# A change to a kernel

A Trainium2 kernel in Tile. Each change is traced through the code before it is run; then its result is given, and at the end why.

## The inputs

From the reference program:

~~~python
D_MODEL = 1024
BATCH = 1
SEQ = 2048
DEPTH = 1
CHUNK = 64
N_MIXERS = 3
PLE_DIM = 256
D_FF = 4 * D_MODEL
NORM_EPS = 1e-6
SSM_GROUP = 16
SSM_GROUPS = D_MODEL // SSM_GROUP
SSM_STATE = 64
DT_MIN = 1e-3
DT_MAX = 1e-1
CONV_WIDTH = 3
FOX_HEAD_DIM = 64
FOX_HEADS = D_MODEL // FOX_HEAD_DIM
Q_BLOCK = 128
N_SSM_LAYERS = len(range(0, DEPTH, N_MIXERS))
N_CONV_LAYERS = len(range(1, DEPTH, N_MIXERS))
N_FOX_LAYERS = len(range(2, DEPTH, N_MIXERS))
kernel_name = "interleaved_s5_shortconv_fox_trunk"
_drawn_inputs = setup_inputs
def setup_inputs(seed: int = 0) -> dict:
    key = jax.random.key(seed)
    ks = jax.random.split(key, 26)
    f32 = jnp.float32
    nrm = lambda k, shape, s: jax.random.normal(k, shape, f32) * s
    gain = lambda k, shape: 1.0 + 0.05 * jax.random.normal(k, shape, f32)
    ns, nc, nf = N_SSM_LAYERS, N_CONV_LAYERS, N_FOX_LAYERS
    G, P, H = SSM_GROUPS, SSM_STATE, SSM_GROUP
    lam_im_init = jnp.broadcast_to(jnp.arange(P, dtype=f32) * math.pi, (ns, G, P))
    return {
        "x": nrm(ks[0], (BATCH, SEQ, D_MODEL), 1.0),
        "p": nrm(ks[1], (DEPTH, BATCH, SEQ, PLE_DIM), 1.0),
        "norm_mix": gain(ks[2], (DEPTH, D_MODEL)),
        "norm_ffn": gain(ks[3], (DEPTH, D_MODEL)),
        "norm_ple": gain(ks[4], (DEPTH, D_MODEL)),
        "norm_final": gain(ks[5], (D_MODEL,)),
        "ssm_lam_re": -0.5 + 0.01 * jax.random.normal(ks[6], (ns, G, P), f32),
        "ssm_lam_im": lam_im_init + 0.01 * jax.random.normal(ks[7], (ns, G, P), f32),
        "ssm_log_dt": jax.random.uniform(ks[8], (ns, G), f32, math.log(DT_MIN), math.log(DT_MAX)),
        "ssm_b_re": nrm(ks[9], (ns, G, P, H), (2 * H) ** -0.5),
        "ssm_b_im": nrm(ks[10], (ns, G, P, H), (2 * H) ** -0.5),
        "ssm_c_re": nrm(ks[11], (ns, G, H, P), (2 * P) ** -0.5),
        "ssm_c_im": nrm(ks[12], (ns, G, H, P), (2 * P) ** -0.5),
        "ssm_d": nrm(ks[13], (ns, D_MODEL), 1.0),
        "ssm_w_glu": nrm(ks[14], (ns, D_MODEL, 2 * D_MODEL), D_MODEL ** -0.5),
        "conv_w_in": nrm(ks[15], (nc, D_MODEL, 3 * D_MODEL), D_MODEL ** -0.5),
        "conv_w": nrm(ks[16], (nc, CONV_WIDTH, D_MODEL), CONV_WIDTH ** -0.5),
        "conv_w_out": nrm(ks[17], (nc, D_MODEL, D_MODEL), D_MODEL ** -0.5),
        "fox_w_in": nrm(ks[18], (nf, D_MODEL, 3 * D_MODEL + FOX_HEADS), D_MODEL ** -0.5),
        "fox_b_f": 3.0 + 0.5 * jax.random.normal(ks[19], (nf, FOX_HEADS), f32),
        "fox_w_out": nrm(ks[20], (nf, D_MODEL, D_MODEL), D_MODEL ** -0.5),
        "mlp_w1": nrm(ks[21], (DEPTH, D_MODEL, D_FF), D_MODEL ** -0.5),
        "mlp_w2": nrm(ks[22], (DEPTH, D_FF, D_MODEL), D_FF ** -0.5),
        "ple_w": nrm(ks[23], (DEPTH, PLE_DIM, D_MODEL), PLE_DIM ** -0.5),
        "ple_gate_w": nrm(ks[24], (DEPTH, D_MODEL, D_MODEL), D_MODEL ** -0.5),
    }
def setup_inputs(seed=0):
    import zlib
    import numpy as np
    out = dict(_drawn_inputs(seed))
    spreads = {}
    factors = {'norm_mix': 2.73,
     'norm_ple': 26.102,
     'ssm_lam_re': 64.0,
     'ssm_log_dt': 2.669,
     'ssm_b_re': 10.042,
     'ssm_b_im': 9.838,
     'ssm_c_re': 3.74,
     'ssm_c_im': 10.011}
    for name, (base, spread) in spreads.items():
        noise = np.random.default_rng([zlib.crc32(name.encode()), seed]).standard_normal(out[name].shape)
        drawn = base * np.exp(spread * noise) if base else spread * noise
        out[name] = __import__('jax').numpy.asarray(drawn.astype(out[name].dtype))
    for name, factor in factors.items():
        out[name] = (out[name] * factor).astype(out[name].dtype)
    return out
~~~

## The kernel

This version passes the check below. Parts that the changes do not touch are left out, as marked.

~~~python
import math
from contextlib import ExitStack
import concourse.bass as bass
import concourse.tile as tile
from concourse import mybir
from concourse.masks import make_identity
from concourse._compat import with_exitstack
F32 = mybir.dt.float32
F32R = mybir.dt.float32r
I32 = mybir.dt.int32
AF = mybir.ActivationFunctionType
ALU = mybir.AluOpType
PSUM = bass.MemoryType.PSUM
DRAM = bass.MemoryType.DRAM
P = 128
L = 2048
D = 1024
G = 64
H = 16
S = 64
T = 8
C = 128
HALF = T * C
KT = D // P
DFF = 4 * D
PLE = 256
# ... lines 27 to 33 stand in the diff
    ctx: ExitStack,
    tc: tile.TileContext,
    x: bass.AP,
    p: bass.AP,
    norm_mix: bass.AP,
    norm_ffn: bass.AP,
    norm_ple: bass.AP,
# ... lines 41 to 45 left out
    b_im: bass.AP,
    c_re: bass.AP,
    c_im: bass.AP,
    d_skip: bass.AP,
    w_glu: bass.AP,
    w1: bass.AP,
    w2: bass.AP,
# ... lines 53 to 65 stand in the diff
    def tt(o, a, b, op):
        return dve.tensor_tensor(out=o, in0=a, in1=b, op=op)
    def mul(o, a, b):
        return tt(o, a, b, ALU.mult)
    def add(o, a, b):
        return tt(o, a, b, ALU.add)
    def sub(o, a, b):
        return tt(o, a, b, ALU.subtract)
    def ts(o, a, s1, op0, s2=None, op1=None):
        if s2 is None:
            return dve.tensor_scalar(out=o, in0=a, scalar1=s1, scalar2=None, op0=op0)
        return dve.tensor_scalar(out=o, in0=a, scalar1=s1, scalar2=s2, op0=op0, op1=op1)
    def stt(o, a, s, b, op0, op1):
        return dve.scalar_tensor_tensor(out=o, in0=a, scalar=s, in1=b, op0=op0, op1=op1)
    def f32(ap):
        return ap.bitcast(F32)
    const = ctx.enter_context(tc.tile_pool(name="const", bufs=1))
    small = ctx.enter_context(tc.tile_pool(name="small", bufs=2))
# ... lines 84 to 90 stand in the diff
    v_d = dram.tile([NOCT, P, 8 * P], F32, name="v_d")
    k_d = dram.tile([G, H, 15 * H], F32, name="k_d")
    y_d = dram.tile([KT, P, T, C], F32, name="y_d")
    pp_d = dram.tile([2, T, P, D], F32, name="pp_d")
    ident = const.tile([P, P], F32, name="ident")
    make_identity(nc, ident)
    al = const.tile([P, 8, NOCT, 2, 2, 4], F32, name="al")
    carry = const.tile([P, 2, 32], F32, name="carry")
    dve.memset(carry, 0.0)
    g_ffn = const.tile([P, KT], F32, name="g_ffn")
    g_ple = const.tile([P, KT], F32, name="g_ple")
    def rstd_steps(ss, n, name, res):
        v = small.tile([P, T], F32, tag="rs_v", name=f"v_{name}")[:, :n]
        ts(v, ss, 1.0 / D, ALU.mult, EPS, ALU.add)
        yield
        h = small.tile([P, T], I32, tag="rs_h", name=f"h_{name}")[:, :n]
        ts(h, v.bitcast(I32), 1, ALU.logical_shift_right)
        yield
        hf = small.tile([P, T], F32, tag="rs_f", name=f"hf_{name}")[:, :n]
        dve.tensor_copy(out=hf, in_=h)
        yield
        yi = small.tile([P, T], I32, tag="rs_i", name=f"yi_{name}")[:, :n]
        ts(yi, hf, -1.0, ALU.mult, 1597463007.0, ALU.add)
        yield
        y = yi.bitcast(F32)
        for k in range(3):
            q = small.tile([P, T], F32, tag="rs_q", name=f"q{k}_{name}")[:, :n]
            mul(q, y, y)
            yield
            stt(q, q, -0.5, v, ALU.mult, ALU.mult)
            yield
            y2 = small.tile([P, T], F32, tag=f"rs_y{k}", name=f"y{k}_{name}", bufs=4 if k == 2 else 2)[:, :n]
            if k == 2:
                res.append(y2)
            stt(y2, q, 1.5, y, ALU.add, ALU.mult)
            yield
            y = y2
    def rstd_of(ss, n, name):
        res = []
        for _ in rstd_steps(ss, n, name, res):
# ... lines 131 to 133 left out
        tiles = []
# ... lines 135 to 140 left out
    def stat_squares(hb, tiles, ss=None):
# ... lines 142 to 151 left out
    s5 = ExitStack()
    par = s5.enter_context(tc.tile_pool(name="par", bufs=1, side="right"))
    tmp = ExitStack()
    pr0 = tmp.enter_context(tc.tile_pool(name="pr0", bufs=1, side="right"))
    ldt = pr0.tile([P, G], F32, name="ldt")
    sp.dma_start(out=ldt, in_=log_dt[0].partition_broadcast(P))
    lamn = pr0.tile([G, 2, 2, S], F32, name="lamn")
    for d in range(2):
        sp.dma_start(out=lamn[:, 0, d], in_=lam_re[0])
        sp.dma_start(out=lamn[:, 1, d], in_=lam_im[0])
    bn = [pr0.tile([G, S, H], F32, name=f"bn{i}") for i in range(2)]
    cn = [pr0.tile([G, H, S], F32, name=f"cn{i}") for i in range(2)]
    gmix = pr0.tile([G, H], F32, name="gmix")
    sp.dma_start(out=gmix, in_=norm_mix[0].rearrange("(g h) -> g h", h=H))
    for i, b in enumerate((b_re, b_im)):
        sp.dma_start(out=bn[i], in_=b[0])
        pool.tensor_tensor(out=bn[i], in0=bn[i], in1=gmix[:].unsqueeze(1).broadcast_to([G, S, H]), op=ALU.mult)
    for i, c in enumerate((c_re, c_im)):
        sp.dma_start(out=cn[i], in_=c[0])
    dn = pr0.tile([H, 2, 4, 32], F32, name="dn")
    pool.memset(dn, 0.0)
    sp.dma_start(out=dn[:, 0, :, 0:H], in_=d_skip[0].rearrange("(j q h) -> j q h", q=4, h=H))
    sp.dma_start(out=dn[:, 1, :, 0:H], in_=norm_mix[0].rearrange("(j q h) -> j q h", q=4, h=H))
    gn = pr0.tile([KT, 2, P], F32, name="gn")
    sp.dma_start(out=gn[:, 0], in_=norm_ffn[0].rearrange("(k q) -> k q", q=P))
    sp.dma_start(out=gn[:, 1], in_=norm_ple[0].rearrange("(k q) -> k q", q=P))
    xs0 = stat_loads(0)
    sgn = pr0.tile([P, 1], F32, name="sgn")
    pool.memset(sgn[0:S], 1.0)
    pool.memset(sgn[S:P], -1.0)
    zpad = pr0.tile([P, KT, 7 * H], F32, name="zpad")
    pool.memset(zpad, 0.0)
    sp.dma_start(
        out=k_d[:].rearrange("(a b) h r -> (b h) a r", b=8)[:, :, 0:7 * H], in_=zpad)
    def ptile(name, shape=(P, G), dt=F32):
        return pr0.tile(list(shape), dt, name=name)
    startup = ExitStack()
    startup.enter_context(tc.manual_schedule(engines={mybir.EngineType.Activation}))
    tpl = ps_tp.tile([P, 2, G], F32, tag="tp", name="tp_lam")
    for i in range(2):
        pe.transpose(out=tpl[:, i], in_=lamn[:, i].rearrange("g d s -> g (d s)"),
                     identity=ident[0:G, 0:G])
    lam = ptile("lam", (P, 2, G))
    act.copy(lam, tpl)
    lr, li = lam[:, 0], lam[:, 1]
    z1 = par.tile([P, G + 1, H], F32, name="z1")
# ... lines 198 to 212 stand in the diff
    for hh in range(2):
        hs = slice(hh * 8, hh * 8 + 8)
        act.activation(y1[:, :, hs], turned(c_of[0], c_of[1], hh, "c1", ps_s5, "s5"), AF.Copy, scale=sgn[:, 0:1])
        act.activation(y2[:, :, hs], turned(c_of[1], c_of[0], hh, "c2", ps_s5, "s5"), AF.Copy, scale=-1.0)
    LOG2E = 1.4426950408889634
    LN2_HI = 0.693145751953125
    LN2_LO = 1.4286067653301404e-06
    def exp_of(o, a, name):
# ... lines 221 to 223 left out
        ts(t, xc, LOG2E, ALU.mult, MAGIC + 127.0, ALU.add)
# ... lines 225 to 227 left out
        stt(r, n, -LN2_HI, xc, ALU.mult, ALU.add)
        stt(r, n, -LN2_LO, r, ALU.mult, ALU.add)
        q = ptile(f"q_{name}")
        ts(q, r, 1.0 / 5040, ALU.mult)
        for k in range(6, 0, -1):
            stt(q, q, 1.0 / math.factorial(k), r, ALU.add, ALU.mult)
        e = ptile(f"e_{name}", dt=I32)
        ts(e, t[:].bitcast(I32), 0x1FF, ALU.bitwise_and, 23, ALU.logical_shift_left)
        stt(o, q, 1.0, e[:].bitcast(F32), ALU.add, ALU.mult)
# ... lines 237 to 239 left out
    mul(th, li, dt)
    la = ptile("la")
    mul(la, lr, dt)
# ... lines 243 to 245 left out
    ts(t_sc, th, 2.0 / math.pi, ALU.mult, MAGIC, ALU.add)
# ... lines 247 to 249 left out
    stt(r_sc, n_sc, -1.5703125, th, ALU.mult, ALU.add)
    stt(r_sc, n_sc, -4.837512969970703e-4, r_sc, ALU.mult, ALU.add)
    stt(r_sc, n_sc, -7.549789948768648e-8, r_sc, ALU.mult, ALU.add)
    z_sc = ptile("z_sc")
    mul(z_sc, r_sc, r_sc)
    sn = ptile("sn")
    ts(sn, z_sc, -1.9515295891e-4, ALU.mult, 8.3321608736e-3, ALU.add)
# ... lines 257 to 285 left out
    pw_r = par.tile([P, 9, G], F32, name="pw_r")
    pw_i = par.tile([P, 9, G], F32, name="pw_i")
# ... lines 288 to 321 left out
    for i, (cc, dst) in enumerate(((c1, zm), (c2, zt))):
        for hh in range(2):
# ... lines 324 to 327 left out
    tps = ps_tp.tile([P, 64], F32, tag="tp", name="tp_small")
# ... lines 329 to 342 left out
    dg = par.tile([P, H, H], F32, name="dg")
    mul(dg, dl[:].unsqueeze(2).broadcast_to([P, H, H]), mask16[:].unsqueeze(1).broadcast_to([P, H, H]))
    stat_squares(0, xs0[8:12], ss0)
    act.activation(z2[0:S], z1[S:P, 0:G], AF.Copy, scale=-1.0)
    act.activation(z2[S:P], z1[0:S, 0:G], AF.Copy)
    stat_squares(0, xs0[12:], ss0)
    for lo, n in ((1, 1), (2, 2), (4, 4)):
        q1 = pr0.tile([P, 4, G], F32, tag="q1", name=f"q1_{lo}", bufs=2)[:, :n]
        q2 = pr0.tile([P, 4, G], F32, tag="q2", name=f"q2_{lo}", bufs=2)[:, :n]
        q3 = pr0.tile([P, 4, G], F32, tag="q3", name=f"q3_{lo}", bufs=2)[:, :n]
        q4 = pr0.tile([P, 4, G], F32, tag="q4", name=f"q4_{lo}", bufs=2)[:, :n]
        ar, ai = pw_r[:, 1:n + 1], pw_i[:, 1:n + 1]
        br = pw_r[:, lo:lo + 1].broadcast_to([P, n, G])
        bi = pw_i[:, lo:lo + 1].broadcast_to([P, n, G])
        mul(q1, ar, br)
        mul(q2, ai, bi)
        mul(q3, ar, bi)
        mul(q4, ai, br)
        sub(pw_r[:, lo + 1:lo + 1 + n], q1, q2)
        add(pw_i[:, lo + 1:lo + 1 + n], q3, q4)
    def pair(k, kind, r):
        return al[:, k, :, kind, r]
    sq = [small.tile([P, NOCT, 4], F32, name=f"sq{i}", bufs=1) for i in range(2)]
    for e in range(2):
        ls = slice(e * S, e * S + S)
        pr = pw_r[ls, 8].rearrange("p (o i e) -> p e o i", e=2, i=4)[:, e]
        pi = pw_i[ls, 8].rearrange("p (o i e) -> p e o i", e=2, i=4)[:, e]
        pool.tensor_copy(out=pair(0, 0, 0)[ls], in_=pr)
        pool.tensor_copy(out=pair(0, 1, 0)[ls], in_=pi)
    for k in range(8):
        r, i_ = pair(k, 0, 0), pair(k, 1, 0)
        pool.tensor_copy(out=pair(k, 0, 1), in_=r)
        pool.tensor_scalar(out=pair(k, 1, 1), in0=i_, scalar1=-1.0, scalar2=None, op0=ALU.mult)
        if k < 7:
            pool.tensor_tensor(out=sq[0], in0=r, in1=r, op=ALU.mult)
            pool.tensor_tensor(out=sq[1], in0=i_, in1=i_, op=ALU.mult)
            pool.tensor_tensor(out=pair(k + 1, 0, 0), in0=sq[0], in1=sq[1], op=ALU.subtract)
            pool.tensor_tensor(out=sq[0], in0=r, in1=i_, op=ALU.mult)
            pool.tensor_scalar(out=pair(k + 1, 1, 0), in0=sq[0], scalar1=2.0, scalar2=None, op0=ALU.mult)
    startup.close()
    tmp.close()
    beside = []
    def tick(n=None):
# ... lines 386 to 393 stand in the diff
            self.g0, self.nm = 8 * o, f"{hb}_{o}"
        def tile(self, name, shape, tag=None):
            tag = tag or name
            if self.hb == 0 and tag in SHARED:
                return wp.tile(list(shape), F32, tag="w", name=f"{name}_{self.nm}")
            return self.sb.tile(list(shape), F32, tag=tag, name=f"{name}_{self.nm}", bufs=self.nb.get(tag, 1))
        def load(self):
            self.xl = self.tile("xl", (P, T, P))
            sp.dma_start(out=self.xl, in_=xv[self.hb, :, :, self.o * P:(self.o + 1) * P])
        def norm(self):
            o, xl = self.o, self.xl
            self.xn = self.tile("xn", (P, 8, T, H))
            for t in range(T):
                act.activation(self.xn[:, :, t], xl[:, t].rearrange("p (g h) -> p g h", h=H), AF.Copy,
                               scale=self.rstd[0][:, t:t + 1])
            if self.hb:
                self.wm = self.tile("wm", (P, 8, P))
                sp.dma_start(out=self.wm[:].rearrange("p g m -> p (g m)"), in_=w_d[o])
        def turn(self):
            self.u = self.tile("u", (P, 8, C))
            for k in range(2):
                ps = ps_tp.tile([P, 4, C], F32, tag="tp", name=f"tpu_{self.nm}_{k}")
                for j in range(4):
                    pe.transpose(out=ps[:, j], in_=self.xn[:, 4 * k + j].rearrange("p t h -> p (t h)"),
                                 identity=ident)
                act.copy(self.u[:, 4 * k:4 * k + 4], ps)
        def powers(self, pw, sl):
# ... lines 421 to 472 stand in the diff
                        lhs = z1[:, g:g + 2].rearrange("p g h -> p (g h)")
                        qs = slice(32 * q, 32 * q + 32)
                        pe.matmul(out=kp[qs, j, 0:H], lhsT=lhs, rhs=y1[:, g], start=True, stop=True,
                                  tile_position=(0, 32 * q))
                        pe.matmul(out=kp[qs, j, H:P], lhsT=lhs,
                                  rhs=vm[:, 4 * j + q, 0:7].rearrange("p k h -> p (k h)"), start=True, stop=True,
                                  tile_position=(0, 32 * q))
                kt = self.tile("kt", (P, 2, P))
                act.copy(kt, kp)
                self.kt = kt
        def place_k(self):
# ... lines 484 to 490 stand in the diff
                        in_=kt[32 * q:32 * q + H])
            self.mm = self.tile("mm", (P, 8, P))
            for s in range(T):
                sp.dma_start(
# ... lines 495 to 500 stand in the diff
                for i in range(4):
                    pe.matmul(out=ps[:, i], lhsT=self.wm[:, 2 * i + e], rhs=self.u[:, 2 * i + e], start=True, stop=True)
                for c in range(2):
# ... lines 504 to 510 stand in the diff
                a_ = al[:, k, o].rearrange("p a r i -> p (a r i)").unsqueeze(2).broadcast_to([P, 16, n])
                s_ = src.rearrange("p r i c -> p (r i) c").unsqueeze(1).broadcast_to([P, 2, 8, n])
                mul(t_, a_, s_)
                t4 = tm[:, :16 * n].rearrange("p (a r i n) -> p a r i n", a=2, r=2, i=4)
                return t4[:, 0], t4[:, 1, ::-1]
            for k in range(6 if self.hb else 7):
                l = 1 << k
                t1, t2 = amul(k, xs[:, :, :, l - 1::2 * l], C // (2 * l))
                yield
                dst = xs[:, :, :, 2 * l - 1::2 * l]
                add(dst, dst, t1)
# ... lines 522 to 532 stand in the diff
                yield
                dst = es[:, :, :, l::2 * l]
                add(dst, t1, xs[:, :, :, l - 1::2 * l])
# ... lines 536 to 555 stand in the diff
                    pe.matmul(out=o_, lhsT=self.dd[:, gl], rhs=self.vm[:, gl].rearrange("p k h -> p (k h)"),
                              start=True, stop=False)
# ... lines 558 to 566 stand in the diff
        def outs_turned(self):
            ym = self.tile("ym", (P, 8, C), tag="xn")
            for k in range(2):
                ps = ps_mm.tile([P, 4, C], F32, tag="mm", name=f"y_{self.nm}_{k}")
                for j in range(4):
                    gl = 4 * k + j
                    pe.matmul(out=ps[:, j], lhsT=self.vm[:, gl].rearrange("p k h -> p (k h)"), rhs=self.dd[:, gl],
                              start=True, stop=False)
                    pe.matmul(out=ps[:, j], lhsT=self.mm[:, gl], rhs=self.u[:, gl], start=False, stop=True)
                act.activation(ym[:, 4 * k:4 * k + 4], ps, AF.Gelu_apprx_tanh)
            yv = y_d[self.o].rearrange("(g h) t c -> t h g c", h=H)
            for t in range(T):
                pool.dma_start(out=yv[t], in_=ym[t * H:(t + 1) * H])
    def together(gens, *at):
        gens, n, at = list(gens), 0, list(at)
        while gens:
            gens = [g for g in gens if next(g, StopIteration) is not StopIteration]
            n += 1
            while at and at[0][0] <= n:
                at.pop(0)[1]()
    ah, al_ = {}, {}
    def new_act(kt, th, nm):
        ah[kt, th] = actp.tile([P, 512], F32R, tag="act", name=f"ah_{nm}_{kt}_{th}")
        al_[kt, th] = actp.tile([P, 512], F32R, tag="act", name=f"al_{nm}_{kt}_{th}")
        return ah[kt, th], al_[kt, th]
    def split(h_, l_, src):
        act.copy(h_, src)
        sub(l_, src, f32(h_))
    lows = []
    def sink0(kt, th, ps):
        h_, l_ = new_act(kt, th, "y0")
        act.copy(h_, ps)
        lows.append(lambda: sub(l_[:], ps, f32(h_[:])))
    def low(n):
        for _ in range(min(n, len(lows))):
            lows.pop(0)()
    class Ple:
        wh, wl, raw = {}, {}, {}
        def __init__(self, hb, th):
            self.hb, self.th, self.nm = hb, th, f"{hb}_{th}"
            self.last = (hb, th) == (1, 1)
        @classmethod
        def load_weights(cls):
            for k in range(2):
                for dh in range(2):
                    cls.raw[k, dh] = actp.tile([P, 512], F32, tag="act", name=f"plw_{k}_{dh}")
                    sp.dma_start(out=cls.raw[k, dh], in_=ple_w[0, k * P:(k + 1) * P, dh * 512:(dh + 1) * 512])
        @classmethod
        def weights(cls):
            for i, raw in cls.raw.items():
                cls.wh[i] = actp.tile([P, 512], F32R, tag="act", name="plwh_%d_%d" % i)
                cls.wl[i] = actp.tile([P, 512], F32R, tag="act", name="plwl_%d_%d" % i)
                act.copy(cls.wh[i], raw)
# ... lines 620 to 623 left out
        def tiles(self, name, dt=F32):
            if self.last:
                t = wp.tile([P, 2, 512], dt, tag="w", name=f"{name}_{self.nm}")
                return [t[:, k] for k in range(2)]
            return [actp.tile([P, 512], dt, tag="act", name=f"{name}_{self.nm}_{k}")[:] for k in range(2)]
        def load(self):
            self.pl = [t.rearrange("p (a b) -> p a b", a=2) for t in self.tiles("pl")]
            for j in range(2):
                sp.dma_start(out=self.pl[j], in_=pv[self.hb, :, 4 * self.th + 2 * j:4 * self.th + 2 * j + 2])
        def turn(self):
# ... lines 634 to 640 stand in the diff
                act.copy(self.h[k], pf)
                act.copy(self.f[k], pf)
        def rest(self):
            self.lo = self.tiles("plo", F32R)
            for k in range(2):
                sub(self.lo[k], self.f[k], f32(self.h[k]))
        def product(self, ts_):
            wh, wl = self.wh, self.wl
            for t in ts_:
# ... lines 650 to 656 stand in the diff
                        pe.matmul(out=ps, lhsT=self.lo[k][:, cs_], rhs=wh[k, dh], start=False, stop=k == 1)
                    act.copy(o_[:, dh], ps)
                act.dma_start(out=pp_d[self.hb, 4 * self.th + t], in_=o_[:].rearrange("p a b -> p (a b)"))
    wv = w_glu[0].rearrange("(k q) (s m) -> k q s m", q=P, s=2)
    EARLY = 5
    early = {}
    def early_load():
        for k in range(0, EARLY, 2):
            raw = wp.tile([P, 2, 512], F32, tag="w", name=f"raw_e{k}")
            for i in range(min(2, EARLY - k)):
                sp.dma_start(out=raw[:, i].rearrange("p (a b) -> p a b", a=2), in_=wv[k + i, :, :, 0:256])
                early["raw", k + i] = raw[:, i]
    def early_high():
        for k in range(EARLY):
            w_ = wp.tile([P, 2, 512], F32R, tag="w", name=f"w_glu_0_0_{k}")
            act.copy(w_[:, 0], early["raw", k])
            early["w", k] = w_[:, 0], w_[:, 1]
    def early_low():
        for k in range(EARLY):
            h_, l_ = early["w", k]
            sub(l_, early["raw", k], f32(h_))
            yield
    def early_product(t, which):
        if ("ps", t) not in early:
            early["ps", t] = ps_mm.tile([P, 2, 256], F32, tag="mm", name=f"glu_0_0_{t}")
        pf = early["ps", t][:].rearrange("p s m -> p (s m)")
        cs_ = slice(t * C, t * C + C)
        for k in range(EARLY):
            wh, wl = early["w", k]
            for i in which:
# ... lines 687 to 696 stand in the diff
        rs0, rs1, s1 = [], [], []
        octs = [Octet(o, 0, sp0, nb0, rs0, sink0) for o in range(NOCT)]
        pairs = [octs[2 * k:2 * k + 2] for k in range(NP)]
        def each(k, *names):
            if 0 <= k < NP:
                for name in names:
                    for q in pairs[k]:
# ... lines 704 to 727 stand in the diff
            ples[j].load()
        todo = []
        def some(n):
            for _ in range(min(n, len(todo))):
                q, t = todo.pop(0)
                q.product((t,))
        def late_squares():
            s1.append(small.tile([P, T], F32, tag="s1", name="s1_1"))
            for t in range(T):
                tl = wp.tile([P, D], F32, tag="w", name=f"xld_1_{t}")
                pool.dma_start(out=tl, in_=xv[1, :, t])
                act.activation(tl, tl, AF.Square, accum_out=s1[0][:, t:t + 1])
                yield
        squares = late_squares()
        def square(n=1):
            for _ in range(n):
                next(squares, None)
# ... lines 745 to 774 stand in the diff
                for q in mine:
                    if k:
                        q.load()
                    q.turn()
                if more:
                    some(3)
                else:
                    early_load()
            def rest():
                if k == 0:
                    Ple.weights_rest()
                for q in mine:
                    q.rest()
# ... lines 788 to 820 stand in the diff
    def load_x(hb):
        for t in range(T):
            xt[hb, t] = xp.tile([P, D], F32, tag="x", name=f"x{hb}_{t}")
            sp.dma_start(out=xt[hb, t], in_=xv[hb, :, t])
    tmps, aps = [], []
    def tmp_tile(nm, n=512):
        pool_, width = tmps[-1]
        return pool_.tile([P, width], F32, tag="t", name=nm, bufs=3)[:, :n]
    def weight(srcs, nm, parts=None):
        raw = rawp.tile([P, 512], F32, tag="raw", name=f"raw_{nm}")
        w = 512 // len(srcs)
        for i, src in enumerate(srcs):
            sp.dma_start(out=raw[:, i * w:(i + 1) * w] if len(src.shape) == 2
                         else raw[:].rearrange("p (a b) -> p a b", a=src.shape[1]), in_=src)
        if parts is None:
            w_ = wp.tile([P, 2, 512], F32R, tag="w", name=f"w_{nm}")
# ... lines 837 to 839 left out
    def mm3(ps, lh, ll, rh, rl, first, last):
        pe.matmul(out=ps, lhsT=lh, rhs=rh, start=first, stop=False)
        pe.matmul(out=ps, lhsT=lh, rhs=rl, start=False, stop=False)
        pe.matmul(out=ps, lhsT=ll, rhs=rh, start=False, stop=last)
    def half_rstd(hb, th, nm):
        ss = small.tile([P, 2, 4], F32, tag="ss2", name=f"ss_{nm}")
        for t in range(4):
            for k in range(2):
                junk = tmp_tile(f"jk_{nm}_{t}_{k}")
                act.activation(junk, xt[hb, 4 * th + t][:, k * 512:(k + 1) * 512], AF.Square,
                               accum_out=ss[:, k, t:t + 1])
        s1 = small.tile([P, 4], F32, tag="ss1", name=f"s1_{nm}")
        add(s1, ss[:, 0], ss[:, 1])
        return rstd_of(s1[:, :], 4, nm)
    def transposed(hb, th, gain, nm, ks=range(KT)):
        for k in ks:
            ps = ps_tp.tile([P, 4, C], F32, tag="tp", name=f"tpx_{nm}_{k}_{th}")
            for t in range(4):
                pe.transpose(out=ps[:, t], in_=xt[hb, 4 * th + t][:, k * P:(k + 1) * P], identity=ident)
            h_, l_ = new_act(k, th, nm)
            pf = ps[:].rearrange("p t c -> p (t c)")
            act.activation(h_, pf, AF.Copy, scale=gain[:, k:k + 1])
            stt(l_, pf, gain[:, k:k + 1], f32(h_[:]), ALU.mult, ALU.subtract)
    AHEAD = {4: (0, 1), 5: (2, 3), 6: (4, 5), 7: (6, 7)}
    FIRST = 1
    def glu(hb, between, mid=lambda: None):
# ... lines 866 to 868 left out
                parts = [aps[0].tile([P, 512], F32R, tag="at", name=f"w{c}_glu_{k}")[:] for c in range(2)]
# ... lines 870 to 877 left out
        last = None
# ... lines 879 to 885 left out
                ps = ps_mm.tile([P, 2, 256], F32, tag="mm", name=f"glu_{hb}_{blk}_{t}")
# ... lines 887 to 892 left out
        for blk in range(4):
            nxt = []
            for t in range(T):
# ... lines 896 to 902 left out
                last = blk, t, ps
# ... lines 904 to 914 left out
    def mlp(hb, ap_):
# ... lines 916 to 924 left out
        def up(g):
            at = {}
            wt = [weight([w1[0, 2 * k * P:2 * (k + 1) * P, g * 256:(g + 1) * 256].rearrange("(a q) f -> q a f", q=P)],
                         f"w1_{hb}_{g}_{k}") for k in range(KT // 2)]
            for th in range(2):
                for f in range(2):
                    ps = ps_mm.tile([P, 512], F32, tag="mm", name=f"up_{hb}_{g}_{f}_{th}")
                    for k in range(KT):
                        o_ = (k % 2) * 256 + f * P
# ... lines 934 to 937 left out
                    a_ = ap_.tile([P, 512], F32, tag="ra", name=f"a_{hb}_{g}_{f}_{th}", bufs=4)
                    stt(a_, ps, 0.0, r, ALU.max, ALU.mult)
                    h_ = ap_.tile([P, 512], F32R, tag="at", name=f"ath_{hb}_{g}_{f}_{th}")
                    l_ = ap_.tile([P, 512], F32R, tag="at", name=f"atl_{hb}_{g}_{f}_{th}")
# ... lines 942 to 950 left out
                    ps = ps_mm.tile([P, 512], F32, tag="mm", name=f"dn_{hb}_{g}_{t}_{dh}")
# ... lines 952 to 964 left out
    def gate(hb, ap_):
# ... lines 966 to 974 left out
        for dh in range(2):
            wt = [weight([gate_w[0, k * P:(k + 1) * P, dh * 512:(dh + 1) * 512]], f"gw_{hb}_{dh}_{k}")
                  for k in range(KT)]
            for t in range(T):
                cs_ = slice((t % 4) * C, (t % 4) * C + C)
                pp = ap_.tile([P, 512], F32, tag="at", name=f"ppl_{hb}_{dh}_{t}")
                sp.dma_start(out=pp, in_=pp_d[hb, t, :, dh * 512:(dh + 1) * 512])
                n = 2 if dh == 1 and t == T - 1 else 1
                for i in range(n):
                    sl = slice(i * 512 // n, (i + 1) * 512 // n)
                    ps = ps_mm.tile([P, 512 // n], F32, tag="mm", name=f"gt_{hb}_{dh}_{t}_{i}")
# ... lines 986 to 1017 left out
    sp1 = sb1.enter_context(tc.tile_pool(name="s5q", bufs=1, reuse_waits="tile"))
# ... lines 1019 to 1031 left out
    for o in range(NOCT):
        b_ = 3 + 10 * o // 3
# ... lines 1034 to 1050 left out
    tmps[-1] = ctx.enter_context(tc.tile_pool(name="tp_", bufs=3, reuse_waits="tile")), 512
    ap_ = ctx.enter_context(tc.tile_pool(name="ap_", bufs=16, reuse_waits="tile"))
    aps.append(ap_)
    g_fin = ap_.tile([P, D], F32, name="g_fin", bufs=1)
    sp.dma_start(out=g_fin, in_=norm_final.partition_broadcast(P))
# ... lines 1056 to 1074 left out
def kernel(**inputs):
# ... lines 1076 to 1081 left out
    arrays, args = {}, []
    for name in _INS:
        a = _np.ascontiguousarray(inputs[name])
        arrays[f"in_{name}_dram"] = a
        args.append(nc.dram_tensor(f"in_{name}_dram", a.shape, _mybir.dt.from_np(a.dtype), kind="ExternalInput").ap())
    for i, (shape, dtype) in enumerate(_OUTS):
        dt = _mybir.dt.from_np(_np.dtype(dtype))
        args.append(nc.dram_tensor(f"out_{i}_dram", shape, dt, kind="ExternalOutput").ap())
# ... lines 1090 to 1093 left out
~~~

## The check

Each version is built for the chip and then run in the instruction-level simulator with its race detector on. The run must end, and the outputs must be finite and agree with the reference within bounds. A version can fail by a data race, a semaphore race, a deadlock, NaN or inf, wrong values, a read of memory that it has not written, or a refusal by the build. The simulator fills memory that was never written with NaN and refuses most reads of bytes that still belong to an earlier tile. Tile gives a tile its slot at its first write; tiles of one tag take their slots in the order in which the code first writes them, while other ready work may be reordered; a deadlock over slots is found when the kernel is built.

## Change 1, to the kernel above

~~~diff
--- before.py
+++ after.py
@@ -27,7 +27,7 @@
 EPS = 1e-6
 NOCT = 8
 MAGIC = 12582912.0
-SHARED = ("xl", "xn", "wm", "gm", "ga", "ym")
+SHARED = ("xl", "xn", "wm", "gm", "ga", "va", "ym")
 MANUAL = {mybir.EngineType.PE, mybir.EngineType.DVE}
 @with_exitstack
 def trunk(
@@ -53,13 +53,9 @@
     ple_w: bass.AP,
     gate_w: bass.AP,
     out: bass.AP,
-    dbg=None,
 ):
     nc = tc.nc
     pe, dve, act, pool, sp = nc.tensor, nc.vector, nc.scalar, nc.gpsimd, nc.sync
-    def dump(name, ap):
-        if dbg and name in dbg:
-            sp.dma_start(out=dbg[name], in_=ap)
     xv = x[0].rearrange("(b c t) d -> b c t d", b=2, t=T)
     ov = out[0].rearrange("(b c t) d -> b c t d", b=2, t=T)
     pv = p[0, 0].rearrange("(b c t) d -> b c t d", b=2, t=T)
@@ -84,7 +80,9 @@
     actp = ctx.enter_context(tc.tile_pool(name="actp", bufs=32))
     ps_tp = ctx.enter_context(tc.tile_pool(name="ps_tp", bufs=2, space=PSUM))
     ps_s5 = ctx.enter_context(tc.tile_pool(name="ps_s5", bufs=2, space=PSUM))
-    ps_mm = ctx.enter_context(tc.tile_pool(name="ps_mm", bufs=4, space=PSUM))
+    sums0 = ExitStack()
+    ps_x = sums0.enter_context(tc.tile_pool(name="ps_x", bufs=2, space=PSUM))
+    ps_mm = None
     wp = ctx.enter_context(tc.tile_pool(name="wp", bufs=11, side="right"))
     dram = ctx.enter_context(tc.tile_pool(name="dram", bufs=1, space=DRAM))
     w_d = dram.tile([NOCT, P, 8 * P], F32, name="w_d")
@@ -198,15 +196,18 @@
     z2 = par.tile([P, G, H], F32, name="z2")
     y1 = par.tile([P, G, H], F32, name="y1")
     y2 = par.tile([P, G, H], F32, name="y2")
-    def turned(above, below, hh, nm, pool_=ps_mm, tag="mm"):
-        ps = pool_.tile([P, 8, G], F32, tag=tag, name=f"bc_{nm}_{hh}")
+    def turned(above, below, hh, nm, pool_=None, tag="s5"):
+        if pool_ is None:
+            ps = ps_x.tile([P, 2, 8, G], F32, tag="x", name=f"bc_{nm}_{hh}")[:, 0]
+        else:
+            ps = pool_.tile([P, 8, G], F32, tag=tag, name=f"bc_{nm}_{hh}")
         for h in range(8):
             for half, src in enumerate((above, below)):
                 if half:
                     pe.matmul(ps[S:P, h], src(hh * 8 + h), ident[0:G, 0:G], start=True, stop=True)
                 else:
                     pe.transpose(out=ps[0:S, h], in_=src(hh * 8 + h), identity=ident[0:G, 0:G])
-        return ps[:].rearrange("p h g -> p g h")
+        return ps[:, :].rearrange("p h g -> p g h")
     b_of = [lambda h, i=i: bn[i][:, :, h] for i in range(2)]
     c_of = [lambda h, i=i: cn[i][:, h, :] for i in range(2)]
     ss0 = stat_squares(0, xs0[:8])
@@ -386,8 +387,8 @@
         for _ in range(n or TICK):
             if beside and next(beside[0], StopIteration) is StopIteration:
                 beside.pop(0)
-    BY_DVE = range(8)
-    START, MID, TICK = 1, 1, 4
+    W_DVE, V_DVE = (0, 1), (0, 2, 4, 6)
+    TICK = 4
     class Octet:
         def __init__(self, o, hb, sb, nb, rstd, sink):
             self.o, self.hb, self.sb, self.nb, self.rstd, self.sink = o, hb, sb, nb, rstd, sink
@@ -421,52 +422,41 @@
             return pw[:, sl, self.g0:self.g0 + 8].rearrange("p k g -> p g k").unsqueeze(3).broadcast_to([P, 8, 8, H])
         def spread(self, z):
             return z[:, self.g0:self.g0 + 8].unsqueeze(2).broadcast_to([P, 8, 8, H])
+        def outer(self, pw, sl, za, zb, tags, on_pool):
+            a_ = self.tile(tags[0], (P, 8, 8, H), tag=tags[1])
+            b_ = self.tile(tags[2], (P, 8, 8, H), tag=tags[3])
+            for t, w, z in ((a_, pw_r, za), (b_, pw_i, zb)):
+                args = dict(out=t, in0=self.powers(w, sl), in1=self.spread(z), op=ALU.mult)
+                (pool if on_pool else dve).tensor_tensor(**args)
+                if not on_pool:
+                    tick()
+            (pool if on_pool else dve).tensor_tensor(out=a_, in0=a_, in1=b_, op=ALU.add)
+            if not on_pool:
+                tick()
+            return a_
         def make_w(self):
-            rv = slice(7, None, -1)
-            gm = self.tile("gm", (P, 8, 8, H))
-            ga = self.tile("ga", (P, 8, 8, H))
-            mul(gm, self.powers(pw_r, rv), self.spread(z1))
-            tick()
-            mul(ga, self.powers(pw_i, rv), self.spread(z2))
-            tick()
-            if self.o in BY_DVE:
-                add(gm, gm, ga)
-                tick()
-            self.gm, self.ga = gm, ga
+            self.gm = self.outer(None, slice(7, None, -1), z1, z2, ("gm", "gm", "ga", "ga"), self.o not in W_DVE)
         def turn_w(self):
-            gm, ga = self.gm, self.ga
             self.wm = self.tile("wm", (P, 8, P))
             for k in range(2):
                 ps = ps_tp.tile([P, 4, P], F32, tag="tp", name=f"tpw_{self.nm}_{k}")
                 for j in range(4):
-                    a_, b_ = (z[:, 4 * k + j].rearrange("p s h -> p (s h)") for z in (gm, ga))
-                    if self.o in BY_DVE:
-                        pe.transpose(out=ps[:, j], in_=a_, identity=ident)
-                    else:
-                        pe.matmul(out=ps[:, j], lhsT=a_, rhs=ident, start=True, stop=False)
-                        pe.matmul(out=ps[:, j], lhsT=b_, rhs=ident, start=False, stop=True)
+                    pe.transpose(out=ps[:, j], in_=self.gm[:, 4 * k + j].rearrange("p s h -> p (s h)"), identity=ident)
                 act.copy(self.wm[:, 4 * k:4 * k + 4], ps)
             sp.dma_start(out=w_d[self.o], in_=self.wm[:].rearrange("p g m -> p (g m)"))
         def make_v(self):
             o, g0 = self.o, self.g0
-            last = self.hb == 0 and o == NOCT - 1
-            self.vm = vm = self.tile("vm", (P, 8, 8, H), tag="gm" if last else "vm")
             if self.hb:
-                sp.dma_start(out=vm[:].rearrange("p g k h -> p (g k h)"), in_=v_d[o])
+                self.vm = self.tile("vm", (P, 8, 8, H))
+                sp.dma_start(out=self.vm[:].rearrange("p g k h -> p (g k h)"), in_=v_d[o])
             else:
-                va = self.tile("va", (P, 8, 8, H), tag="ga")
-                mul(vm, self.powers(pw_r, slice(1, 9)), self.spread(y1))
-                tick()
-                mul(va, self.powers(pw_i, slice(1, 9)), self.spread(y2))
-                tick()
-                add(vm, vm, va)
-                tick()
-                sp.dma_start(out=v_d[o], in_=vm[:].rearrange("p g k h -> p (g k h)"))
+                self.vm = self.outer(None, slice(1, 9), y1, y2, ("vm", "vm", "va", "va"), o not in V_DVE)
+                sp.dma_start(out=v_d[o], in_=self.vm[:].rearrange("p g k h -> p (g k h)"))
         def make_k(self):
             o, g0 = self.o, self.g0
             if self.hb == 0:
                 vm = self.vm
-                kp = ps_mm.tile([P, 2, P], F32, tag="mm", name=f"kp_{self.nm}")
+                kp = ps_s5.tile([P, 2, P], F32, tag="s5", name=f"kp_{self.nm}")
                 for j in range(2):
                     for q in range(4):
                         g = g0 + 4 * j + q
@@ -484,7 +474,7 @@
             o, g0 = self.o, self.g0
             if self.hb == 0:
                 kt = self.kt
-                add(kt[:, :, 0:H], kt[:, :, 0:H], dg[:, 2 * o:2 * o + 2])
+                pool.tensor_tensor(out=kt[:, :, 0:H], in0=kt[:, :, 0:H], in1=dg[:, 2 * o:2 * o + 2], op=ALU.add)
                 for q in range(4):
                     sp.dma_start(
                         out=k_d[g0:g0 + 8].rearrange("(j q) h r -> q h j r", q=4)[q, :, :, 7 * H:],
@@ -495,6 +485,14 @@
                     out=self.mm[s * H:(s + 1) * H],
                     in_=k_d[g0:g0 + 8].rearrange("g h r -> h g r")[:, :, (7 - s) * H:(7 - s) * H + P])
         def sums(self):
+            if self.hb == 0:
+                self.xs = ps_x.tile([P, 2, 4, C], F32, tag="x", name=f"xs_{self.nm}")
+                for i in range(4):
+                    for c in range(2):
+                        for e in range(2):
+                            pe.matmul(self.xs[e * S:(e + 1) * S, c, i], self.wm[:, 2 * i + e, c * S:(c + 1) * S],
+                                      self.u[:, 2 * i + e], start=True, stop=True)
+                return
             self.xs = self.tile("xs", (P, 2, 4, C))
             for e in range(2):
                 ps = ps_s5.tile([P, 4, C], F32, tag="s5", name=f"s{e}_{self.nm}")
@@ -504,7 +502,6 @@
                     act.copy(self.xs[e * S:(e + 1) * S, c], ps[c * S:(c + 1) * S])
         def scan(self):
             xs, o, i0 = self.xs, self.o, 4 * self.o
-            self.es = es = self.tile("es", (P, 2, 4, C))
             tm = self.tile("tm", (P, 16 * (C // 2)))
             def amul(k, src, n):
                 t_ = tm[:, :16 * n].rearrange("p (a n) -> p a n", n=n)
@@ -522,11 +519,21 @@
                 yield
                 add(dst, dst, t2)
                 yield
+            cr = carry[:, :, i0:i0 + 4].unsqueeze(3)
+            if self.hb == 0:
+                for k in range(5, -1, -1):
+                    l = 1 << k
+                    t1, t2 = amul(k, xs[:, :, :, 2 * l - 1:C - 1:2 * l], C // (2 * l) - 1)
+                    yield
+                    dst = xs[:, :, :, 3 * l - 1::2 * l]
+                    add(dst, dst, t1)
+                    yield
+                    add(dst, dst, t2)
+                    yield
+                return
+            self.es = es = self.tile("es", (P, 2, 4, C))
             e0 = es[:, :, :, 0:1]
-            cr = carry[:, :, i0:i0 + 4].unsqueeze(3)
             pool.tensor_copy(out=e0, in_=cr)
-            if self.hb == 0:
-                pool.tensor_copy(out=cr, in_=xs[:, :, :, C - 1:C])
             for k in range(6, -1, -1):
                 l = 1 << k
                 t1, t2 = amul(k, es[:, :, :, 0::2 * l], C // (2 * l))
@@ -536,20 +543,32 @@
                 yield
                 add(dst, dst, t2)
                 yield
-        def stack(self, quick=False):
-            xs, es = self.xs, self.es
-            dd = xs[:].rearrange("p r i c -> p (r i c)").rearrange("p (i e c) -> p i e c", i=4, e=2)
+        def stack(self, by_dve=0):
+            xs = self.xs
+            if self.hb:
+                dd = xs[:].rearrange("p r i c -> p (r i c)").rearrange("p (i e c) -> p i e c", i=4, e=2)
+            else:
+                dd = self.tile("dd", (P, 4, 2, C))
+                pool.memset(dd[:, :, :, 0:1], 0.0)
+            n = 0
             for e in range(2):
                 for c in range(2):
-                    if quick and (e, c) != (0, 0):
-                        dve.tensor_copy(out=dd[c * S:(c + 1) * S, :, e], in_=es[e * S:(e + 1) * S, c])
+                    if self.hb:
+                        act.copy(dd[c * S:(c + 1) * S, :, e], self.es[e * S:(e + 1) * S, c])
+                        continue
+                    n += 1
+                    o_, i_ = dd[c * S:(c + 1) * S, :, e, 1:], xs[e * S:(e + 1) * S, c, :, 0:C - 1]
+                    if n > 4 - by_dve:
+                        dve.tensor_copy(out=o_, in_=i_)
                     else:
-                        act.copy(dd[c * S:(c + 1) * S, :, e], es[e * S:(e + 1) * S, c])
-            self.dd = dd.rearrange("p i e c -> p (i e) c")
-        def outs(self, pool_=ps_mm, bank="mm"):
+                        act.copy(o_, i_)
+            if self.hb == 0:
+                act.copy(carry[:, :, 4 * self.o:4 * self.o + 4].unsqueeze(3), xs[:, :, :, C - 1:C])
+            self.dd = dd[:, :, :, :].rearrange("p i e c -> p (i e) c")
+        def outs(self):
             self.ym = self.tile("ym", (P, T, P), tag="xn" if self.hb else "ym")
             for k in range(2):
-                ps = pool_.tile([P, 4, T, H], F32, tag=bank, name=f"y_{self.nm}_{k}")
+                ps = ps_s5.tile([P, 4, T, H], F32, tag="s5", name=f"y_{self.nm}_{k}")
                 for j in range(4):
                     gl = 4 * k + j
                     o_ = ps[:, j].rearrange("p t h -> p (t h)")
@@ -558,9 +577,9 @@
                     pe.matmul(out=o_, lhsT=self.u[:, gl], rhs=self.mm[:, gl], start=False, stop=True)
                 act.activation(self.ym[:, :, 64 * k:64 * k + 64].rearrange("p t (g h) -> p g t h", h=H), ps,
                                AF.Gelu_apprx_tanh)
-        def back(self, pool_=ps_mm, bank="mm"):
+        def back(self):
             for k in range(2):
-                ps = pool_.tile([P, 4, C], F32, tag=bank, name=f"tpy_{self.nm}_{k}")
+                ps = ps_tp.tile([P, 4, C], F32, tag="tp", name=f"tpy_{self.nm}_{k}")
                 for j in range(4):
                     pe.transpose(out=ps[:, j], in_=self.ym[:, 4 * k + j], identity=ident)
                 self.sink(self.o, k, ps[:].rearrange("p t c -> p (t c)"))
@@ -634,7 +653,7 @@
             self.h = self.tiles("ph", F32R)
             self.f = self.tiles("pf")
             for k in range(2):
-                ps = ps_mm.tile([P, 4, C], F32, tag="mm", name=f"tpp_{self.nm}_{k}")
+                ps = ps_tp.tile([P, 4, C], F32, tag="tp", name=f"tpp_{self.nm}_{k}")
                 for t in range(4):
                     pe.transpose(out=ps[:, t], in_=self.pl[t // 2][:, t % 2, k * P:(k + 1) * P], identity=ident)
                 pf = ps[:].rearrange("p t c -> p (t c)")
@@ -650,7 +669,7 @@
                 cs_ = slice(t * C, t * C + C)
                 o_ = wp.tile([P, 2, 512], F32, tag="w", name=f"po_{self.nm}_{t}")
                 for dh in range(2):
-                    ps = ps_mm.tile([P, 512], F32, tag="mm", name=f"pp_{self.nm}_{t}_{dh}")
+                    ps = ps_s5.tile([P, 512], F32, tag="s5", name=f"pp_{self.nm}_{t}_{dh}")
                     for k in range(2):
                         pe.matmul(out=ps, lhsT=self.h[k][:, cs_], rhs=wh[k, dh], start=k == 0, stop=False)
                         pe.matmul(out=ps, lhsT=self.h[k][:, cs_], rhs=wl[k, dh], start=False, stop=False)
@@ -687,10 +706,9 @@
                 lhs = al_[k, 0] if i == 2 else ah[k, 0]
                 pe.matmul(out=pf, lhsT=lhs[:, cs_], rhs=wl if i == 1 else wh, start=k == 0 and i == 0, stop=False)
     sp0 = s5.enter_context(tc.tile_pool(name="s5p", bufs=1, side="right"))
-    nb0 = dict(u=4, vm=3, mm=2, xs=4, es=2, tm=2, kt=2)
+    nb0 = dict(u=4, vm=4, mm=4, dd=2, tm=2, kt=2)
     NP = NOCT // 2
-    R0 = (4, 6, 9, 12)
-    R1 = (9, 12, 15, 18)
+    RB = (7, 9, 13, 15)
     PLE_TURN = {0: (0, 1), 1: (2,), 2: (3,)}
     ples = [Ple(j // 2, j % 2) for j in range(4)]
     with tc.manual_schedule(engines=MANUAL):
@@ -704,24 +722,16 @@
                         getattr(q, name)()
         each(0, "load")
         for i, q in enumerate(pairs[0]):
-            if i == START:
+            if i:
                 beside.append(stat_steps(0, ss0, rs0))
             q.make_w()
             q.turn_w()
-            if i < START:
-                continue
-            q.make_v()
-        if START:
-            pairs[0][0].make_v()
-        pairs[1][0].make_w()
+        each(1, "make_w")
         while beside:
             tick()
-        for q in pairs[0]:
-            q.norm()
-            q.turn()
-            q.sums()
-            if q is octs[MID]:
-                pairs[1][0].turn_w()
+        each(0, "norm", "turn", "sums")
+        pairs[0][0].make_v()
+        pairs[0][1].make_v()
         each(1, "load")
         Ple.load_weights()
         for j in PLE_TURN[0]:
@@ -745,30 +755,6 @@
         for k in range(NP):
             more = k + 1 < NP
             mine = [ples[j] for j in PLE_TURN.get(k, ())]
-            if not more:
-                square(2)
-            each(k - 1, "stack")
-            if k:
-                each(k + 1, "load")
-            if k and more:
-                pairs[k + 1][0].make_w()
-                pairs[k + 1][0].turn_w()
-            each(k - 1, "outs")
-            if more:
-                some(2)
-            else:
-                square(2)
-            if k:
-                pairs[k][0].make_v()
-            if more:
-                pairs[k + 1][1].make_w()
-            if k:
-                pairs[k][1].make_v()
-            each(k, "make_k")
-            each(k - 1, "back")
-            if more:
-                pairs[k + 1][1].turn_w()
-            each(k + 1, "norm", "turn", "sums")
             def fill():
                 if k == 0:
                     Ple.weights()
@@ -788,33 +774,59 @@
                     todo.extend((q, t) for t in range(4))
                 if k == 0:
                     some(2)
-            at = [(n, lambda: low(1)) for n in (R0 if more else R1)]
+            def first():
+                if k:
+                    each(k - 1, "outs")
+                if more:
+                    some(1)
+                else:
+                    square(2)
+                if k:
+                    pairs[k - 1][0].back()
+                each(k, "make_k")
+            def second():
+                if k:
+                    pairs[k - 1][1].back()
+                    each(k + 1, "load")
+                if more:
+                    some(1)
+                else:
+                    square(2)
+            def third():
+                each(k + 1, "turn_w", "norm", "turn")
+            at = [(1, first), (RB[1], second), (RB[3], third)]
+            at += [(n, lambda: low(1)) for n in RB]
             if not more:
                 at += [(n, f) for n in (20, 24, 28, 32) for f in (square, lambda: some(1))]
                 at.append((36, early_high))
-            at += [(2 if more else 16, lambda: each(k, "place_k")), (at[3][0] + 1, fill), (40, rest)]
-            together((q.scan() for q in pairs[k]), *sorted(at, key=lambda a: a[0]))
+            at += [(RB[3], lambda: each(k, "place_k")), (RB[3] + 1, fill), (38, rest)]
+            together((q.scan() for q in pairs[k]), *sorted(at, key=lambda a: (a[0], a[1] in (second, third))))
+            pairs[k][0].stack(2)
+            if more:
+                pairs[k + 1][0].sums()
+            pairs[k][1].stack(2)
+            if more:
+                pairs[k + 1][0].make_v()
+                pairs[k + 1][1].sums()
+                pairs[k + 1][1].make_v()
+                each(k + 2, "make_w")
         a, b = pairs[-1]
-        a.stack(True)
-        b.stack(True)
+        sums0.close()
+        ps_mm = ctx.enter_context(tc.tile_pool(name="ps_mm", bufs=4, space=PSUM))
         early_product(0, (0, 2))
-        a.outs(ps_s5, "s5")
-        b.outs(ps_s5, "s5")
+        a.outs()
+        b.outs()
         early_product(1, (0, 2))
         together([rstd_steps(s1[0][:, :], T, "x1", rs1), early_low()])
-        a.back(ps_tp, "tp")
+        a.back()
         low(2)
         early_product(2, (0, 2))
-        b.back(ps_tp, "tp")
+        b.back()
         low(2)
         early_product(3, (0, 2))
         for t in range(4):
             early_product(t, (1,))
-    dump("ah", f32(ah[0, 0][:]))
-    dump("al", f32(al_[0, 0][:]))
     s5.close()
-    if dbg:
-        return
     xp = ctx.enter_context(tc.tile_pool(name="xp", bufs=8, reuse_waits="tile"))
     rawp = ctx.enter_context(tc.tile_pool(name="rawp", bufs=5, side="right", reuse_waits="tile"))
     xt = {}
~~~

### Trace

1. Hunks in order.
 - `SHARED` gains "va", which moves that tile to `wp` tag "w" (11 slots).
 - `dbg`/`dump` go.
 - PSUM: `ps_mm` (4 banks) becomes `ps_x` (2 bufs) and `ps_mm = None`. `turned` uses `ps_x` by default.
 - `BY_DVE`, `START`, `MID` go; `W_DVE`, `V_DVE` come.
 - `outer` builds gm and vm on GpSimd or VectorE.
 - `make_k` uses `ps_s5`; `place_k` adds on GpSimd.
 - `sums`, `scan`, `stack` for hb 0 keep `xs` in PSUM and run an inclusive scan in place.
 - `outs`, `back`, Ple `turn` and `product` change banks.
 - `nb0`, `RB`, the start sequence and the loop over k are rewritten. `sums0.close()` is followed by a new `ps_mm`.

2. PSUM space. `[P, 2, 8, G]` is 2·8·64·4 = 4096 B, and `xs` `[P, 2, 4, C]` is also 4096 B: two banks each, times 2 bufs gives 4. With `ps_tp` 2 and `ps_s5` 2 the total is 8, exactly the core's 8. After `sums0.close()` the four go to `ps_mm`. SBUF in `sp0`: before, 16+12+8+16+8+8+2 = 70 KiB; now u 16, vm 16, mm 16, dd 8, tm 8, kt 2 = 66 KiB. This shrinks.

3. Is `ps_mm` used while None? The old default arguments `pool_=ps_mm` are gone. `make_k`, `outs`, `back`, `turn` and `product` now name `ps_s5` or `ps_tp`. `early_product` and `outs_turned` read the enclosing variable when called, after `ps_mm = ctx.enter_context(...)`. The lines that turn b are left out; through `turned` they get `ps_x`.

4. `sums`, hb 0: output `xs[e*S:(e+1)*S, c, i]`, lhsT `wm[:, 2i+e, c*S:(c+1)*S]` (K 128, M 64), rhs `u` (N 128). Each output is 512 B inside one bank. The old code copied `ps[c*S:(c+1)*S]` to `xs[e*S:, c]`, so the mapping is the same. Four matmuls with `start=True` share a bank and the same partitions; by the Trainium skill (PSUM) this clears bits, not data, and nothing accumulates. All 16 regions are written, so no NaN is left.

5. Operand rules in `scan`. `mul(t_, a_, s_)` has `a_` in SBUF and `s_` in PSUM; `add(dst, dst, t1)` has one PSUM input and fp32 output. The Trainium skill's limit of one PSUM tensor input for VectorE holds. The old `pool.tensor_copy(out=cr, in_=xs...)` would have been GpSimd on PSUM; for hb 0 it is gone and `act.copy(carry...)` replaces it. `pool.memset(dd...)` and the `kt` add touch SBUF only.

6. Scan arithmetic. The up-sweep runs k 0..6. Down-sweep:
 - k=5: l=32, source 63:127:64 is {63}, n = 128/64−1 = 1, dst 95::64 is {95}.
 - k=2: l=4, source 7:127:8 has 15 elements, n = 15, dst 11::8 ends at 123, 15 elements.
 - k=0: source 1:127:2 has 63, dst 2::2 has 63; 16·63 = 1008 fits `tm` 1024.
 Position 3l−1 holds the sum over its own l entries and gains a^l times the prefix at 2l−1, so the result is inclusive prefixes. Source and destination are disjoint.

7. Does the shift equal the old exclusive scan? `carry` is zero in hb 0, so E[0]=0 and E[c]=inclusive[c−1]. `dd[..., 0:1]` is zeroed, `dd[..., 1:]` takes `xs[..., 0:C-1]`, and carry takes `xs[C-1]`. Layout (i e) gives gl = 2i+e as `outs` indexes it. Right. With `by_dve` 2, e=0 goes to ScalarE and e=1 to VectorE, both reading the same banks; Tile serializes two engines on one bank of a tensor.

8. Do the late callbacks fire? Yields are 7·3 + 6·3 = 39, so n reaches 40. `rest` at 38 and `early_high` at 36 fire; the old 40 was moved down with the shorter scan.

9. `ps_tp` has 2 slots, and each `back` holds both until its `low`. Iteration k≥1: n=1 `first` ends with octet 0's `back` and then `make_k` in `ps_s5`. Lows come at 7 and 9. At 9 the sort key puts the low (False) before `second`, so both slots are free for octet 1's `back`. Lows at 13 and 15 precede `third`, whose `turn_w` needs `ps_tp`; `fill` at 16 comes after. In the tail, `a.back(); low(2)` precedes `b.back()`. No cycle here.

10. `ps_x`: `pairs[k][0].stack(2)` ends the reads of slot one before `pairs[k+1][0].sums()`; likewise for the second. `dd` (2): pair k's are read by `outs` at n=1 of k+1, before the next stack. `vm` (4): pairs k and k+1 overlap, 4. `u` (4): pair k−1 ends at n=1, pair k+1 is turned at 15, 4. `mm` peaks at 2, `kt` at 2.

11. `wp` tag "w", 11 slots, in code order. Start: xl0, xl1, wm0, wm1, gm2, gm3 plus a transient ga: at most 7; `norm` adds two xn, 8. Middle (k=1): gm4, gm5, ym0, ym1, po, then xl4, xl5: about 7. At k=2 ple 3 adds pl, h, f beside wm6, wm7: 5. Last: raw 3, w_glu 5, ym 2 makes 10, with h and lo released by the product at 32. Always within 11.

12. `actp`, 32 slots. After k=0: wh/wl 8 and h/lo of two ples 8, so 16, once `rest` frees f and raw. k=1: backs add 8, product 4 frees 4, and `fill` takes it to 26. k=2: 28 after both backs, 24 after `some(3)`. k=3: 24 + 8 = 32, exactly full. Products at 20, 24, 28, 32 must release the weights before `a.back`. Product count: 2 (k=0) + 5 (k=1) + 5 (k=2) + 4 = 16, all of them. So 8 free, then 4 + 4 again give 32. It closes with nothing spare.

13. Read-before-write of objects: pair 1's gm is made by `each(1, "make_w")`; pairs 2 and 3 by `each(k + 2, "make_w")` at the end of k=0 and 1. Pair 1 is loaded before the loop, pairs 2 and 3 in `second` at k=1, 2, ahead of `third`. `rs0` is filled by `while beside: tick()` before `norm`. `place_k` at 15 precedes `outs`. vm for k+1 precedes `make_k`.

14. GpSimd `outer`: fp32 SBUF operands, all starting at partition 0, with three free dims and a reversed step in `powers`. The startup code already runs GpSimd with a broadcast operand; the Trainium skill does not bar a negative step there. The in-place add keeps each core on its own partitions.

15. Left open: the hb 1 call sites and the b turning are left out. hb 1's branches of `sums`, `scan` and `stack` keep their old data path, and carry still reaches `e0`. `sums0.close()` frees the last-opened PSUM pool after the final stack reads, and Tile orders the reuse.

16. Weighing: the riskiest new access is the `ps_tp` tile held across `back`; the sort key `a[1] in (second, third)` with `RB` closes it. Next is `actp` at exactly 32, closed by the product at 32. No fault was found on the printed lines, so the forecast is a pass, with residual doubt over builder rules on the pool closing and reopening.

Verdict before the run: it passes the check (chance of passing: 80 in 100).

### Result

The version passed the check.

## Why change 1 passed

A near version deadlocked:

~~~text
DeadlockException: Deadlock detected!
Tile dd_0_4_2053 (needed by I-2054, InstMemset from kernel.py::552) is waiting for a slot of tag 'dd' of pool 's5p' (bufs=2); all of that tag's slots are held by dd_0_2_1571, dd_0_3_1595.
Tile tpy_0_1_0_1325 (needed by I-1326, InstMatmult from kernel.py::584) is waiting for a slot of tag 'tp' of pool 'ps_tp' (bufs=2); all of that tag's slots are held by tpy_0_0_0_1309, tpy_0_0_1_1317.
If the tiles on a line above must be live at the same time, raise bufs= for their tag or give some of them another tag.
  line 1098, in kernel: with _tile.TileContext(nc) as tc:
~~~

From that version to this one:

~~~diff
--- before.py
+++ after.py
@@ -709,6 +709,5 @@
     nb0 = dict(u=4, vm=4, mm=4, dd=2, tm=2, kt=2)
     NP = NOCT // 2
-    R0 = (4, 6, 9, 12)
-    R1 = (9, 12, 15, 18)
+    RB = (7, 9, 13, 15)
     PLE_TURN = {0: (0, 1), 1: (2,), 2: (3,)}
     ples = [Ple(j // 2, j % 2) for j in range(4)]
@@ -757,20 +756,4 @@
             more = k + 1 < NP
             mine = [ples[j] for j in PLE_TURN.get(k, ())]
-            if not more:
-                square(2)
-            if k:
-                each(k - 1, "outs")
-                each(k + 1, "load")
-            if more:
-                each(k + 1, "turn_w")
-                if k == 0:
-                    each(0, "make_k")
-                some(2)
-                each(k + 1, "norm", "turn")
-            else:
-                square(2)
-            if k:
-                each(k - 1, "back")
-                each(k, "make_k")
             def fill():
                 if k == 0:
@@ -792,10 +775,31 @@
                 if k == 0:
                     some(2)
-            at = [(n, lambda: low(1)) for n in (R0 if more else R1)]
+            def first():
+                if k:
+                    each(k - 1, "outs")
+                if more:
+                    some(1)
+                else:
+                    square(2)
+                if k:
+                    pairs[k - 1][0].back()
+                each(k, "make_k")
+            def second():
+                if k:
+                    pairs[k - 1][1].back()
+                    each(k + 1, "load")
+                if more:
+                    some(1)
+                else:
+                    square(2)
+            def third():
+                each(k + 1, "turn_w", "norm", "turn")
+            at = [(1, first), (RB[1], second), (RB[3], third)]
+            at += [(n, lambda: low(1)) for n in RB]
             if not more:
                 at += [(n, f) for n in (20, 24, 28, 32) for f in (square, lambda: some(1))]
                 at.append((36, early_high))
-            at += [(2 if more else 16, lambda: each(k, "place_k")), (at[3][0] + 1, fill), (40, rest)]
-            together((q.scan() for q in pairs[k]), *sorted(at, key=lambda a: a[0]))
+            at += [(RB[3], lambda: each(k, "place_k")), (RB[3] + 1, fill), (38, rest)]
+            together((q.scan() for q in pairs[k]), *sorted(at, key=lambda a: (a[0], a[1] in (second, third))))
             pairs[k][0].stack(2)
             if more:
~~~

The change moves `back` from `ps_mm`'s four banks, where the two octets' four tiles fitted, to `ps_tp`'s two slots. Octet 0's `back` fills both with `tpy_0_0_0` and `tpy_0_0_1`. Each slot comes free only after its queued `sub(l_[:], ps, f32(h_[:]))`, which `low` issues.

The passing version puts two lows first. `RB = (7, 9, 13, 15)` gives lows at 7 and 9, `second` is placed at 9, and the key `a[1] in (second, third)` sorts it after the low there. Octet 1's `back` then finds both slots released.

The near version ran `each(k - 1, "back")` whole, ahead of every low of that iteration. The message shows I-1326 of `tpy_0_1_0` waiting on exactly those two tiles.

The message does not name what held the lows. Likely it is the "act" tag: `al_` of octet 0 is first written in `low`, after `ah` of octet 1 in code order. By the stated order rule for one tag it must wait for that `ah`, which waits for the blocked transposes.

The `dd_0_4` line is likely downstream: `dd_0_2` and `dd_0_3` are released by pair 1's `outs`, later on the stuck PE order.

That tiles of one tag are first written in code order comes from the check's description; that octet 0's two tiles still hold both slots comes from the message.

The trace in hindsight. The forecast was right. Step 9 decided it: two `ps_tp` slots, lows at 7 and 9, and the sort key ahead of `second`. It tests slot counts, but does not name the likely "act" tag order that ties octet 0's `al_` to octet 1's `ah`.

Step 1 is wrong on one point that the verdict does not rest on: before the change `va` was built with `tag="ga"`, which was already in `SHARED`, so it was already in `wp` under tag "w" and did not move there. Recounted: PSUM 4 + 2 + 2 = 8 banks, `sp0` 70 to 66 KiB, 39 yields, products 2 + 5 + 5 + 4 = 16, and `actp` 24 + 8 = 32 in the last iteration and again in the tail.

Steps 3, 12 and 15 lean on left-out lines: the b turning, `Ple.weights_rest`, and the hb 1 call sites. The pass settles step 16's doubt over closing `sums0` and opening `ps_mm`, and step 14's over the build accepting the reversed step on GpSimd; it settles nothing about the chip.

To carry over. When transposes move to a PSUM pool with fewer slots and their last reader is a deferred instruction, check that those readers are issued before the next group of tiles. Check also that the reader's own output tile does not queue, in its tag's first-write order, behind a tile that the blocked group must write.
